# A change to a kernel

A Trainium2 kernel in raw Bass. Each change is traced through the code before it is run; then its result is given, and at the end why.

## The inputs

From the reference program:

~~~python
D_MODEL = 1024
BATCH = 1
SEQ = 512
DEPTH = 2
CHUNK = 64
N_META = 16
Q_BLOCK = 128
N_MIXERS = 3
NEG_INF = -1e30
REL_BUCKETS = 32
REL_MAX_DIST = 128
REL_HEADS = 16
D_FF = 2816
A_HEADS = 8
A_HD = 64
A_VD = 2 * A_HD
B_HEADS = 16
B_Q_RANK = 256
B_KV_RANK = 256
B_VD = 64
IDX_HEADS = 8
IDX_DIM = 64
TOPK_MAX = 256
C_Q_HEADS = 16
C_KV_HEADS = 2
C_GROUP = C_Q_HEADS // C_KV_HEADS
C_HD = 64
WINDOW = 128
WINDOW_CHUNKS = -(-WINDOW // CHUNK)
C_BEHIND = WINDOW_CHUNKS * CHUNK
DEPTH_2 = 1
HEAD_DIM = 64
ATTN_PATTERNS = ((128, 1), (512, 4), (2048, 16))
N_PATTERNS = 3
HEADS_PER_PATTERN = 4
N_ATTN_HEADS = N_PATTERNS * HEADS_PER_PATTERN
ATTN_WIDTH = N_ATTN_HEADS * HEAD_DIM
ATTN_OUT_WIDTH = HEADS_PER_PATTERN * HEAD_DIM
N_KEYS = ATTN_PATTERNS[0][0] // ATTN_PATTERNS[0][1] + 1
REL_MAX_DIST_2 = 2048
SSM_GROUP = 16
SSM_STATE = 64
SSM_WIDTH = 512
SSM_GROUPS = SSM_WIDTH // SSM_GROUP
DT_MIN = 1e-3
DT_MAX = 1e-1
MEM_LEN = 256
XATTN_HEADS = 4
XATTN_HEAD_DIM = 128
def setup_inputs(seed=0):
    out = dict(first_inputs(seed))
    for name, value in second_inputs(seed + 1).items():
        if name != "x":
            out[name + "_2"] = value
    return out
def setup_inputs(seed=0):
    import zlib
    import numpy as np
    out = dict(_drawn_inputs(seed))
    spreads = {}
    factors = {'a_lambda': 3.415,
     'b_q_norm': 8.0,
     'ffn1_norm_2': 8.0,
     'mix_norm_2': 8.0,
     'ssm_a_re_2': 64.0,
     'ssm_a_im_2': 35.472,
     'ssm_log_dt_2': 41.12,
     'ssm_b_re_2': 52.808,
     'ssm_b_im_2': 50.616,
     'ssm_c_re_2': 51.896,
     'ssm_c_im_2': 50.04,
     'mem_norm_2': 8.0,
     'ffn2_norm_2': 24.288,
     'final_norm_2': 7.944,
     'rel_table_2': 3.618}
    for name, (base, spread) in spreads.items():
        noise = np.random.default_rng([zlib.crc32(name.encode()), seed]).standard_normal(out[name].shape)
        drawn = base * np.exp(spread * noise) if base else spread * noise
        out[name] = __import__('jax').numpy.asarray(drawn.astype(out[name].dtype))
    for name, factor in factors.items():
        out[name] = (out[name] * factor).astype(out[name].dtype)
    return out
~~~

## The kernel

This version passes the check below. Parts that the changes do not touch are left out, as marked.

~~~python
import math
from contextlib import ExitStack
import numpy as np
import concourse.bass as bass
from concourse import mybir
F32 = mybir.dt.float32
F32R = mybir.dt.float32r
I32 = mybir.dt.int32
ALU = mybir.AluOpType
ACT = mybir.ActivationFunctionType
AX = mybir.AxisListType
P = 128
D = 1024
KC = D // P
META = 16
SEQ = 512
TOK = META + SEQ
CHUNK = 64
F_FF = 2816
FC = F_FF // P
HEADS = 16
BUCKETS = 32
# ... lines 23 to 38 left out
BIAS_LEN = TOK + P - 1
# ... lines 40 to 43 left out
def folded(ap, n):
    return ap.rearrange("p (a c) -> p a c", a=len(split_tokens(n)))
def build(nc, x_t, meta_t, mem_t, bias_onehot, dil_onehot, rel_bias, dil_table, gains, wi, wo, w_out,
# ... lines 47 to 49 left out
    with top:
        def sb(ctx, name, shape, dt=F32):
            return ctx.enter_context(nc.sbuf_tensor(name, shape, dt))
        retired = []
        def sems(ctx, names):
            got = [ctx.enter_context(nc.semaphore(n)) for n in names.split()]
            with nc.Block() as block:
                @block.gpsimd
                def _(pool):
                    for s in retired:
                        pool.sem_clear(s)
                    for s in got:
                        pool.sem_inc(s, 1)
            retired.clear()
            ctx.callback(retired.extend, got)
            return got
        acc = top.enter_context(nc.psum_tensor("acc", [P, 8, 512], F32))
        h = sb(top, "h", [P, KC, TOK])
        ident = sb(top, "ident", [P, P])
        ones = sb(top, "ones", [P, P])
        ones64 = sb(top, "ones64", [P, P])
        gain = sb(top, "gain", [P, 11, KC])
        eps_t = sb(top, "eps_t", [P, 1])
# ... lines 73 to 77 left out
        bias_there = top.enter_context(nc.semaphore("bias_there"))
        dil_there = top.enter_context(nc.semaphore("dil_there"))
        with ExitStack() as st:
# ... lines 81 to 90 left out
            with nc.Block() as block:
                @block.sync
                def _(sp):
# ... lines 94 to 106 left out
                    sp.dma_start(near_rows, bass.AP(dil_dram.tensor, 0, [[DIL_LEN, SLOTS], [0, P], [1, D0]])
                                 ).then_inc(dil_there, 16)
                    for g in range(2):
                        sp.dma_start(wide_rows[g], bass.AP(dil_dram.tensor, (4 + 4 * g) * DIL_LEN + D0 + g * D1,
                                                           [[DIL_LEN, SLOTS], [0, P], [1, D1]])
                                     ).then_inc(dil_there, 16)
                    sp.wait_ge(moved, 49)
                @block.gpsimd
                def _(pool):
                    pool.memset(ones[:, :], 1.0)
                    pool.memset(eps_t[:, :], EPS)
                    pool.memset(ident[:, :], 0.0).then_inc(zeroed, 1)
                    pool.wait_ge(zeroed, 2)
                    pool.affine_select(out=ident[:, :], in_=ident[:, :], compare_op=ALU.not_equal, fill=1.0,
                                       base=0, pattern=[[-1, P]], channel_multiplier=1)
                @block.vector
                def _(dve):
# ... lines 124 to 128 left out
                    for n, (a, w) in enumerate(cuts_b):
                        dve.wait_ge(vec_mm, 1 + n + 1)
                        dve.tensor_copy(bias_v[:, a:a + w], acc[0:HEADS, n, 0:w]).then_inc(vec_ev, 1)
                    for n, (a, w) in enumerate(cuts_d):
# ... lines 133 to 135 left out
                def _(pe):
                    pe.wait_ge(loaded, 65)
                    pe.wait_ge(filled, 2)
                    for n, (a, w) in enumerate(cuts_b):
                        pe.matmul(acc[0:HEADS, n, 0:w], table[:, :], onehot[:, a:a + w],
                                  start=True, stop=True).then_inc(vec_mm, 1)
                    for n, (a, w) in enumerate(cuts_d):
                        pe.matmul(acc[0:12, len(cuts_b) + n, 0:w], d_table[:, :], d_onehot[:, a:a + w],
                                  start=True, stop=True).then_inc(vec_mm, 1)
        def norm_stage(g, tag, src, at, n, dst=None, hi=None, lo=None, chunks=KC):
            with ExitStack() as st:
                sq = sb(st, tag + "sq", [P, 2, n])
                std = sb(st, tag + "std", [P, n])
                rstd = sb(st, tag + "rstd", [P, n])
                y = sb(st, tag + "y", [P, 2, n]) if dst is None else None
                squared, summed, rooted, normed, rounded, halved = sems(
                    st, " ".join(tag + s for s in ("squared", "summed", "rooted", "normed", "rounded", "halved")))
                pieces = split_tokens(n)
                wide = n // len(pieces)
                with nc.Block() as block:
                    @block.scalar
                    def _(act):
                        for c in range(chunks):
                            if c >= 2:
                                act.wait_ge(summed, 1 + c - 1)
                            act.activation(sq[:, c % 2, :], src[:, c, at:at + n], ACT.Square).then_inc(squared, 1)
                        act.wait_ge(summed, 1 + chunks)
                        act.activation(folded(std[:, :], n), acc[:, 0:len(pieces), 0:wide], ACT.Sqrt,
                                       scale=1.0 / (chunks * P), bias=eps_t[:, :]).then_inc(rooted, 1)
                        if dst is None:
                            for c in range(chunks):
                                act.wait_ge(normed, 1 + c + 1)
                                act.activation(hi[:, c, :], y[:, c % 2, :], ACT.Copy).then_inc(rounded, 1)
                    @block.tensor
                    def _(pe):
                        for c in range(chunks):
                            pe.wait_ge(squared, 1 + c + 1)
                            for b, (a, w) in enumerate(pieces):
                                last = pe.matmul(acc[:, b, 0:w], ones[:, :], sq[:, c % 2, a:a + w],
                                                 start=c == 0, stop=c == chunks - 1)
                            last.then_inc(summed, 1)
                    @block.vector
                    def _(dve):
                        dve.wait_ge(rooted, 2)
                        dve.reciprocal(rstd[:, :], std[:, :])
                        dve.drain()
                        for c in range(chunks):
                            if dst is not None:
                                dve.scalar_tensor_tensor(dst[:, c, :], src[:, c, at:at + n], gain[:, g, c:c + 1],
                                                         rstd[:, :], ALU.mult, ALU.mult)
                                continue
                            if c >= 2:
                                dve.wait_ge(halved, 1 + c - 1)
                            dve.scalar_tensor_tensor(y[:, c % 2, :], src[:, c, at:at + n], gain[:, g, c:c + 1],
                                                     rstd[:, :], ALU.mult, ALU.mult).then_inc(normed, 1)
                            if c >= 1:
                                dve.wait_ge(rounded, 1 + c)
                                dve.tensor_tensor(lo[:, c - 1, :], y[:, (c - 1) % 2, :],
                                                  hi[:, c - 1, :].bitcast(F32), ALU.subtract).then_inc(halved, 1)
                        if dst is None:
                            c = chunks - 1
                            dve.wait_ge(rounded, 1 + chunks)
                            dve.tensor_tensor(lo[:, c, :], y[:, c % 2, :], hi[:, c, :].bitcast(F32),
                                              ALU.subtract).then_inc(halved, 1)
        def ffn_stage(layer, g, tag, at, n):
            pieces = split_tokens(n)
# ... lines 202 to 368 stand in the diff
                w = sb(st, tag + "w", [P, 2, KC * P])
                w0, w1, mm, added = sems(st, " ".join(tag + s for s in "w0 w1 mm added".split()))
                landed = [w0, w1]
                with nc.Block() as block:
                    @block.sync
                    def _(sp):
                        for b in range(2):
                            sp.dma_start(w[:, b, :], w_dram[b]).then_inc(landed[b], 16)
                        with sp.Fori(0, KC // 2 - 1) as i:
                            for b in range(2):
                                sp.wait_ge(mm, 1 + 2 * i + b + 1)
                                sp.dma_start(w[:, b, :], w_dram[bass.ds(2 * i + b + 2, 1)].rearrange(
                                    "a p n -> p (a n)")).then_inc(landed[b], 16)
                    @block.tensor
                    def _(pe):
                        with pe.Fori(0, KC // 2) as i:
                            for b in range(2):
                                pe.wait_ge(landed[b], 1 + 16 * (i + 1))
                                pe.wait_ge(added, 1 + 2 * i + b)
                                for q, (t0, wd) in enumerate(pieces):
                                    for k in range(KC):
                                        last = pe.matmul(acc[:, 2 * b + q, 0:wd], w[:, b, k * P:(k + 1) * P],
                                                         src[:, k, t0:t0 + wd], start=k == 0, stop=k == KC - 1)
                                last.then_inc(mm, 1)
                    @block.vector
                    def _(dve):
                        dve.sem_inc(added, 1)
                        with dve.Fori(0, KC // 2) as i:
                            for b in range(2):
                                dve.wait_ge(mm, 1 + 2 * i + b + 1)
                                for q, (t0, wd) in enumerate(pieces):
                                    hv = h[:, bass.ds(2 * i + b, 1), at + t0:at + t0 + wd].rearrange(
                                        "p o c -> p (o c)")
                                    last = dve.tensor_tensor(hv, acc[:, 2 * b + q, 0:wd], hv, ALU.add)
                                last.then_inc(added, 1)
        def load_bias(block_eng, bw, sem_):
            block_eng.wait_ge(bias_there, 16)
            block_eng.dma_start(bw[:, :, :], bass.AP(bias_rows.tensor, P - 1,
# ... lines 407 to 413 left out
        def diff_stage():
            tiles = [META_TILE] + REAL_TILES
            NT = len(tiles)
            with ExitStack() as st:
                xn = sb(st, "a_xn", [P, KC, TOK])
                norm_stage(1, "a_n_", h, 0, TOK, dst=xn)
# ... lines 420 to 423 left out
        def diff_heads(st, xn, o, tiles, NT):
# ... lines 425 to 427 left out
            sq = sb(st, "a_sq", [P, 2, TOK])
            std = sb(st, "a_std", [P, 2, TOK])
            rstd = sb(st, "a_rstd", [P, 2, TOK])
# ... lines 431 to 446 left out
            (c_in, c_bw, c_dot, c_exp, landed, proj, squared, summed, rooted, qk_ready, v_ready, scored, logits,
             expd, weighed, turned, pt_ready, pv_mm, oh_part, oh_sq, oh_sum, oh_root, o_done) = sems(
# ... lines 449 to 451 left out
            wv = w[:, :].rearrange("p (k c) -> p k c", k=KC)
            pieces = split_tokens(TOK)
            np_ = len(pieces)
            wide = TOK // np_
            flat = acc[:, :, :].rearrange("p b c -> p (b c)")
            BANK = 512
            with nc.Block() as block:
                @block.sync
                def _(sp):
                    sp.dma_start(lam_in[:, :, :], bass.AP(a_lambda.tensor, 0, [[0, P], [64, 4], [1, 64]])
                                 ).then_inc(c_in, 16)
                    sp.dma_start(g_qk[:, :], a_qk_gain).then_inc(c_in, 16)
                    sp.dma_start(g_sub[:, :], a_subln).then_inc(c_in, 16)
                    sp.dma_start(w[:, :], a_qkv[0]).then_inc(landed, 16)
                    load_bias(sp, bw, c_bw)
                    with sp.Fori(1, A_HEADS) as hd:
                        sp.wait_ge(proj, 1 + 3 * hd)
                        sp.dma_start(w[:, :], a_qkv[bass.ds(hd, 1)].rearrange("a p n -> p (a n)")
                                     ).then_inc(landed, 16)
# ... lines 471 to 534 left out
                def _(act):
                    act.wait_ge(c_dot, 2)
                    act.activation(lam_exp[:, :], lam_dot[:, :], ACT.Exp).then_inc(c_exp, 1)
                    def exps(hd, t):
# ... lines 539 to 541 left out
                        for m in range(2):
                            last = act.activation(e[0:P, m, 0:keys], lg[0:P, m, 0:keys], ACT.Exp,
                                                  bias=nmx[0:P, m:m + 1], accum_out=den[0:P, m:m + 1])
                        last.then_inc(expd, 1)
                    with act.Fori(0, A_HEADS) as hd:
# ... lines 547 to 554 left out
                        for s in range(2):
                            act.wait_ge(summed, 1 + 2 * hd + s + 1)
                            act.wait_ge(o_done, 1 + hd)
                            act.activation(folded(std[:, s, :], TOK), acc[:, 6:6 + np_, 0:wide], ACT.Sqrt,
                                           scale=1.0 / 64, bias=eps_t[:, :]).then_inc(rooted, 1)
# ... lines 560 to 576 left out
                        act.activation(folded(std[:, 0, :], TOK), acc[:, 6:6 + np_, 0:wide], ACT.Sqrt,
                                       scale=1.0 / P, bias=eps_t[:, :]).then_inc(oh_root, 1)
# ... lines 579 to 660 left out
        def latents(st, xn, qn, ckv, ckv_t, g_lat, kidx, widx, qidx):
# ... lines 662 to 664 left out
            sq = sb(st, "b_sq", [P, 5, TOK])
            std = sb(st, "b_std", [P, 3, TOK])
            rstd = sb(st, "b_rstd", [P, 3, TOK])
# ... lines 668 to 670 left out
            pieces = split_tokens(TOK)
            np_ = len(pieces)
            wide = TOK // np_
# ... lines 674 to 676 left out
            raw = [(0, 0, SEQ, P), (1, 1, SEQ, P), (2, 2, TOK, P), (3, 4, TOK, P), (None, 6, TOK, 64)]
# ... lines 678 to 681 left out
            with nc.Block() as block:
                @block.sync
                def _(sp):
                    sp.dma_start(g_lat[:, :, :], b_gains).then_inc(landed, 16)
                    sp.dma_start(w[:, :, :], b_in.rearrange("c p n -> p c n")).then_inc(landed, 16)
                    sp.dma_start(w_i[:, :], b_idx).then_inc(landed, 16)
                    sp.dma_start(w_q[:, :], b_qidx).then_inc(landed, 16)
# ... lines 689 to 734 left out
                def _(act):
# ... lines 736 to 741 left out
                    for n, (bank, toks, rows, width) in enumerate(
# ... lines 743 to 745 left out
                        act.activation(folded(std[0:rows, n, 0:toks], toks),
                                       acc[0:rows, bank:bank + len(cut), 0:toks // len(cut)], ACT.Sqrt,
                                       scale=1.0 / width, bias=eps_t[0:rows, :]).then_inc(rooted, 1)
# ... lines 749 to 756 left out
                def _(dve):
# ... lines 758 to 762 left out
                    for n, (toks, rows) in enumerate(((SEQ, P), (TOK, P), (TOK, 64))):
# ... lines 764 to 766 left out
                        if n < 2:
                            to = (qn, ckv)[n]
# ... lines 769 to 796 left out
                def _(act):
                    for n, (i, hd) in enumerate(jobs):
                        keys = META + (i + 1) * P
                        act.wait_ge(scored, 1 + n + 1)
                        if n >= 2:
                            act.wait_ge(added, 1 + n - 1)
                        act.activation(act_r[:, n % 2, 0:keys], flat[:, 1024 * (n % 4):1024 * (n % 4) + keys],
                                       ACT.Relu, scale=64 ** -0.5).then_inc(relued, 1)
# ... lines 805 to 832 left out
        def latent_heads(st, qn, ckv, ckv_t, mb, g_lat, mix):
# ... lines 834 to 836 left out
            sq = sb(st, "l_sq", [P, 2, SEQ])
            std = sb(st, "l_std", [P, SEQ])
            rstd = sb(st, "l_rstd", [P, SEQ])
# ... lines 840 to 851 left out
            landed = [w0, w1]
# ... lines 853 to 856 left out
            with nc.Block() as block:
# ... lines 858 to 872 left out
                def _(pe):
# ... lines 874 to 882 left out
                    with pe.Fori(0, B_HEADS // 2) as i:
                        for u in range(2):
                            hd = 2 * i + u
                            wv = w[:, u, :].rearrange("p (k c) -> p k c", k=2)
# ... lines 887 to 930 left out
                def _(act):
                    def exps(hd, t):
# ... lines 933 to 936 left out
                        act.activation(e[:, t % 2, 0:keys], lg[:, t % 2, 0:keys], ACT.Exp,
                                       bias=nmx[:, t % 2:t % 2 + 1], accum_out=den[:, t % 2:t % 2 + 1]
                                       ).then_inc(expd, 1)
                    with act.Fori(0, B_HEADS // 2) as i:
                        for u in range(2):
# ... lines 942 to 945 left out
                            act.activation(std[:, :], acc[:, 2, :], ACT.Sqrt, scale=1.0 / RANK,
                                           bias=eps_t[:, :]).then_inc(rooted, 1)
# ... lines 948 to 1064 left out
                def _(act):
                    with act.Fori(0, 4) as c:
                        for j in range(4):
                            act.wait_ge(bu_mm, 1 + 4 * c + j + 1)
                            act.wait_ge(scanned, 1 + 4 * c + j)
                            act.activation(xa[:, j % 2, :, PAD:], acc[:, 2 * (j % 2):2 * (j % 2) + 2, :],
                                           ACT.Copy).then_inc(bu_ready, 1)
                    for c in range(4):
                        act.wait_ge(y_pre, 1 + c + 1)
                        act.activation(yg[:, c, :], yg[:, c, :], ACT.Gelu_apprx_tanh)
# ... lines 1075 to 1108 left out
        def scan_operands(st, xn, u, b_t, c_t, pw, d, STEPS):
# ... lines 1110 to 1124 left out
            with nc.Block() as block:
                @block.sync
                def _(sp):
                    sp.dma_start(a[:, :, :], s_a).then_inc(c_in, 16)
                    sp.dma_start(b_in_[:, :, :, :], s_b).then_inc(c_in, 16)
                    sp.dma_start(c_in_[:, :, :, :], s_c).then_inc(c_in, 16)
                    sp.dma_start(d[:, :], s_d).then_inc(c_in, 16)
                    sp.dma_start(w[:, :, :], s_u.rearrange("c p n -> p c n")).then_inc(c_in, 16)
                @block.gpsimd
                def _(pool):
                    pool.memset(groups[:, :], 1.0).then_inc(shape, 1)
                    pool.wait_ge(shape, 2)
                    pool.affine_select(out=groups[:, :], in_=groups[:, :], compare_op=ALU.is_ge, fill=0.0, base=0,
                                       pattern=[[-16, 8]], channel_multiplier=1).then_inc(shape, 1)
                    pool.wait_ge(shape, 3)
                    pool.affine_select(out=groups[:, :], in_=groups[:, :], compare_op=ALU.is_ge, fill=0.0, base=15,
                                       pattern=[[16, 8]], channel_multiplier=-1).then_inc(shape, 1)
# ... lines 1142 to 1181 left out
                def _(dve):
# ... lines 1183 to 1194 left out
                    def rounded(to, x, times):
# ... lines 1196 to 1278 left out
        def dilated_stage(st, xn, at_):
            QKW, NEAR = KC * 384, SEQ + 3
# ... lines 1281 to 1296 left out
            landed = [w0, w1]
            flat = acc[:, :, :].rearrange("p b c -> p (b c)")
            BANK, WIDE = 512, SEQ + 2 * P
            with nc.Block() as block:
# ... lines 1301 to 1316 left out
                def _(pe):
# ... lines 1318 to 1324 left out
                    with pe.Fori(0, SLOTS // 2) as i:
                        for s in range(2):
                            hd = 2 * i + s
                            wq = w[:, s, 0:QKW].rearrange("p (k c) -> p k c", k=KC)
                            wv = w[:, s, QKW:].rearrange("p (k c) -> p k c", k=KC)
# ... lines 1330 to 1435 left out
        def memory_stage(st, xn, xa):
# ... lines 1437 to 1453 left out
                def _(sp):
                    sp.dma_start(mem[:, :, :], mem_t).then_inc(c_mem, 16)
                    sp.wait_ge(c_mem, 17)
            norm_stage(10, "x_n_", mem, 0, MEM, dst=mn)
            with nc.Block() as block:
                @block.sync
                def _(sp):
                    sp.dma_start(w[:, :, :].rearrange("p s n -> p (s n)"), x_qkv[0]).then_inc(landed, 16)
                    with sp.Fori(1, 4) as hd:
                        sp.wait_ge(proj, 1 + 3 * hd)
                        sp.dma_start(w[:, :, :].rearrange("p s n -> p (s n)"),
                                     x_qkv[bass.ds(hd, 1)].rearrange("a p n -> p (a n)")).then_inc(landed, 16)
# ... lines 1466 to 1525 left out
                def _(dve):
# ... lines 1527 to 1532 left out
                    with dve.Fori(0, 4) as hd:
# ... lines 1534 to 1538 left out
                        for t in range(4):
# ... lines 1540 to 1542 left out
                            dve.reciprocal(rden[:, t % 2:t % 2 + 1], den[:, t % 2:t % 2 + 1])
# ... lines 1544 to 1549 left out
        def merge_stage(st, xn, yg, at_, xa, m):
# ... lines 1551 to 1555 left out
            part = sb(st, "g_part", [P, 3, SEQ])
            w0, w1, mm, gated, used, merged = sems(st, "g_w0 g_w1 g_mm g_gated g_used g_merged")
            landed = [w0, w1]
            SIG = (0, 1, 2, 4)
            with nc.Block() as block:
                @block.sync
                def _(sp):
                    for b in range(2):
                        sp.dma_start(w[:, b, :], merge_w[b]).then_inc(landed[b], 16)
                    with sp.Fori(0, KC // 2 - 1) as i:
                        for b in range(2):
                            sp.wait_ge(mm, 1 + NG * (2 * i + b + 1))
                            sp.dma_start(w[:, b, :], merge_w[bass.ds(2 * i + b + 2, 1)].rearrange(
                                "a p n -> p (a n)")).then_inc(landed[b], 16)
                @block.tensor
                def _(pe):
                    with pe.Fori(0, KC // 2) as i:
                        for b in range(2):
                            c = 2 * i + b
                            pe.wait_ge(landed[b], 1 + 16 * (i + 1))
                            at0 = 0
                            for g, (src, n) in enumerate(groups):
# ... lines 1578 to 1584 left out
                                last.then_inc(mm, 1)
                                at0 += n * P
                @block.scalar
                def _(act):
                    with act.Fori(0, KC) as c:
                        act.wait_ge(merged, 1 + c)
                        for n, g in enumerate(SIG):
                            act.wait_ge(mm, 1 + NG * c + g + 1)
                            act.activation(sig[:, n, :], acc[:, g, :], ACT.Sigmoid).then_inc(gated, 1)
                @block.vector
                def _(dve):
                    with dve.Fori(0, KC) as c:
                        for n, (g, s) in enumerate(((3, 3), (5, 1), (6, 2))):
                            dve.wait_ge(mm, 1 + NG * c + g + 1)
                            if n == 0:
                                dve.wait_ge(gated, 1 + 4 * c + 4)
                            dve.tensor_tensor(part[:, n, :], acc[:, g, :], sig[:, s, :], ALU.mult).then_inc(used, 1)
                        dve.drain()
                        dve.tensor_tensor(part[:, 0, :], part[:, 0, :], sig[:, 0, :], ALU.mult)
                        dve.tensor_tensor(part[:, 1, :], part[:, 1, :], part[:, 2, :], ALU.add)
                        dve.drain()
                        dve.tensor_tensor(m[:, bass.ds(c, 1), :].rearrange("p a c -> p (a c)"), part[:, 0, :],
                                          part[:, 1, :], ALU.add).then_inc(merged, 1)
                        dve.drain()
        stages = [
            lambda: ffn_stage(0, 0, "fa_", 0, TOK),
            lambda: diff_stage(),
            lambda: ffn_stage(1, 2, "fb_", 0, TOK),
            lambda: ffn_stage(2, 3, "fc_", 0, TOK),
            lambda: dsa_stage(),
            lambda: ffn_stage(3, 5, "fd_", META, SEQ),
            lambda: ffn_stage(4, 6, "fe_", META, SEQ),
            lambda: mixer_stage(),
            lambda: ffn_stage(5, 8, "ff_", META, SEQ),
        ]
        for n_, s_ in enumerate(stages):
            if first <= n_ < upto:
                s_()
        with ExitStack() as st:
            y = sb(st, "y_out", [P, KC, SEQ])
            if upto == 99:
                norm_stage(9, "fin_", h, META, SEQ, dst=y)
            done, = sems(st, "out_done")
            with nc.Block() as block:
                @block.sync
# ... lines 1630 to 1635 stand in the diff
        out[b if m else rows - 1, x] = 1.0
    return out
def two_sided_bucket(rel):
    half, exact, n = BUCKETS // 2, BUCKETS // 4, np.abs(rel)
    large = exact + (np.log(np.maximum(n, 1).astype(np.float32) / exact)
                     / math.log(128 / exact) * (half - exact)).astype(np.int32)
    return np.where(rel > 0, half, 0) + np.where(n < exact, n, np.minimum(large, half - 1))
def causal_bucket(dist):
    exact = BUCKETS // 2
    large = exact + (np.log(np.maximum(dist, 1).astype(np.float32) / exact) / np.log(2048 / exact)
                     * (BUCKETS - exact)).astype(np.int32)
    return np.where(dist < exact, dist, np.minimum(large, BUCKETS - 1)).astype(np.int32)
def bias_constants():
    rel = np.arange(BIAS_LEN) - (TOK - 1)
    bias = one_hot(two_sided_bucket(rel), np.ones(BIAS_LEN, bool), BUCKETS)
    z0 = np.arange(D0) - (SEQ - 1)
    z1 = np.arange(D1) - (P - 1)
    near = (z0 <= 0) & (z0 >= -128)
    mid = z1 <= 0
# ... lines 1655 to 1658 left out
    return bias, dil
def kernel(**inputs):
# ... lines 1661 to 1667 left out
    return _np.ascontiguousarray(y.transpose(1, 0, 2).reshape(D, SEQ).T)[None]
def arrays_of(_np, i):
# ... lines 1670 to 1680 left out
    wi = _np.stack([_np.stack([w.reshape(KC, P, 2, FC, P)[:, :, :, f].transpose(1, 0, 2, 3).reshape(P, -1)
                               for f in range(FC)]) for w in wi_s])
    wo = _np.stack([w.reshape(2, FC // 2, P, KC, P).transpose(3, 0, 2, 1, 4).reshape(2 * KC, P, -1)
# ... lines 1684 to 1689 left out
    a_qkv = tiles(a, [_np.concatenate([span(s * D + hd * P, P) for s in range(3)]) for hd in range(A_HEADS)])
# ... lines 1691 to 1702 left out
    st = lambda v: v.reshape(SC, P).T
# ... lines 1704 to 1747 left out
~~~

## The check

Each version is built for the chip and then run in the instruction-level simulator with its race detector on. The run must end, and the outputs must be finite and agree with the reference within bounds. A version can fail by a data race, a semaphore race, a deadlock, NaN or inf, wrong values, a read of memory that it has not written, or a refusal by the build. The simulator fills memory that was never written with NaN and refuses most reads of bytes that still belong to an earlier tile.

## Change 1, to the kernel above

~~~diff
--- before.py
+++ after.py
@@ -202,167 +202,192 @@
             np_ = len(pieces)
             wide = n // np_
             HF = FC // 2
+            UP, DN = KC * 2 * P, HF * P
             with ExitStack() as st:
                 xh = sb(st, tag + "xh", [P, KC, n], F32R)
                 xl = sb(st, tag + "xl", [P, KC, n], F32R)
-                norm_stage(g, tag + "n_", h, at, n, hi=xh, lo=xl)
                 gh = sb(st, tag + "gh", [P, FC, n], F32R)
                 gl = sb(st, tag + "gl", [P, FC, n], F32R)
-                raw = sb(st, tag + "raw", [P, 2, KC * 2 * P])
-                wh = sb(st, tag + "wh", [P, 2, KC * 2 * P], F32R)
-                wl = sb(st, tag + "wl", [P, 2, KC * 2 * P], F32R)
+                raw = sb(st, tag + "raw", [P, 2, UP])
+                wh = sb(st, tag + "wh", [P, 2, UP], F32R)
+                wl = sb(st, tag + "wl", [P, 2, UP], F32R)
+                sq = sb(st, tag + "sq", [P, 2, n])
+                rstd = sb(st, tag + "rstd", [P, n])
                 silu = sb(st, tag + "silu", [P, n])
                 prod = sb(st, tag + "prod", [P, n])
-                w0, w1, up_hi, up_lo, up_mm, up_silu, up_prod, up_gh, up_gl = sems(
-                    st, " ".join(tag + s for s in "w0 w1 hi lo mm silu_ prod_ gh_ gl_".split()))
-                up_w = [w0, w1]
+                y = (silu, prod)
+                (w0, w1, rounded, split, sq_a, sq_d, summed, rooted, normed, x_hi, x_lo, up_mm, up_silu, up_prod,
+                 g_hi, g_lo, dn_mm, dn_h) = sems(
+                    st, " ".join(tag + s for s in "w0 w1 rounded split sq_a sq_d summed rooted normed x_hi x_lo "
+                                                  "up_mm up_silu up_prod g_hi g_lo dn_mm dn_h".split()))
+                landed = [w0, w1]
                 with nc.Block() as block:
                     @block.sync
                     def _(sp):
                         for b in range(2):
-                            sp.dma_start(raw[:, b, :], wi[layer, b]).then_inc(up_w[b], 16)
+                            sp.dma_start(raw[:, b, :], wi[layer, b]).then_inc(landed[b], 16)
                         with sp.Fori(0, FC // 2 - 1) as i:
                             for b in range(2):
-                                sp.wait_ge(up_lo, 1 + 2 * i + b + 1)
+                                sp.wait_ge(split, 1 + 2 * i + b + 1)
                                 sp.dma_start(raw[:, b, :], wi[layer, bass.ds(2 * i + b + 2, 1)].rearrange(
-                                    "a p n -> p (a n)")).then_inc(up_w[b], 16)
+                                    "a p n -> p (a n)")).then_inc(landed[b], 16)
+                        with sp.Fori(0, KC) as c:
+                            for b in range(2):
+                                sp.wait_ge(split, 1 + FC - 1 + 2 * c + b)
+                                sp.dma_start(raw[:, b, 0:DN], wo[layer, bass.ds(2 * c + b, 1)].rearrange(
+                                    "a p n -> p (a n)")).then_inc(landed[b], 16)
                     @block.tensor
                     def _(pe):
-                        with pe.Fori(0, FC // 2) as i:
+                        for c in range(KC):
+                            pe.wait_ge((sq_a, sq_d)[c % 2], 1 + c // 2 + 1)
+                            for b, (a, w) in enumerate(pieces):
+                                last = pe.matmul(acc[:, b, 0:w], ones[:, :], sq[:, c % 2, a:a + w],
+                                                 start=c == 0, stop=c == KC - 1)
+                            last.then_inc(summed, 1)
+                        def up_group(b, a, first):
+                            wv = wh[:, b, :].rearrange("p (k a c) -> p k a c", k=KC, a=2)
+                            lv = wl[:, b, :].rearrange("p (k a c) -> p k a c", k=KC, a=2)
+                            for k in range(KC):
+                                if first and a == 0:
+                                    pe.wait_ge(x_lo, 1 + k + 1)
+                                for x, part in ((wv, xh), (wv, xl), (lv, xh)):
+                                    for q, (t0, w) in enumerate(pieces):
+                                        last = pe.matmul(acc[:, 4 * b + 2 * a + q, 0:w], x[:, k, a, :],
+                                                         part[:, k, t0:t0 + w],
+                                                         start=k == 0 and part is xh and x is wv,
+                                                         stop=k == KC - 1 and x is lv)
+                            return last
+                        def up_chunk(i, b, first=False):
+                            pe.wait_ge(split, 1 + 2 * i + b + 1)
+                            if first:
+                                pe.wait_ge(rooted, 2)
+                            else:
+                                pe.wait_ge(up_prod, 1 + 2 * i + b)
+                            for a in range(2):
+                                last = up_group(b, a, first)
+                            last.then_inc(up_mm, 1)
+                        up_chunk(0, 0, True)
+                        up_chunk(0, 1)
+                        with pe.Fori(1, FC // 2) as i:
                             for b in range(2):
-                                pe.wait_ge(up_lo, 1 + 2 * i + b + 1)
-                                pe.wait_ge(up_prod, 1 + 2 * i + b)
-                                wv = wh[:, b, :].rearrange("p (k a c) -> p k a c", k=KC, a=2)
-                                lv = wl[:, b, :].rearrange("p (k a c) -> p k a c", k=KC, a=2)
-                                for a in range(2):
-                                    for q, (t0, w) in enumerate(pieces):
-                                        to = acc[:, 4 * b + 2 * a + q, 0:w]
-                                        for k in range(KC):
-                                            pe.matmul(to, wv[:, k, a, :], xh[:, k, t0:t0 + w],
-                                                      start=k == 0, stop=False)
-                                            pe.matmul(to, wv[:, k, a, :], xl[:, k, t0:t0 + w],
-                                                      start=False, stop=False)
-                                            last = pe.matmul(to, lv[:, k, a, :], xh[:, k, t0:t0 + w],
-                                                             start=False, stop=k == KC - 1)
-                                last.then_inc(up_mm, 1)
+                                up_chunk(i, b)
+                        pe.wait_ge(up_prod, 1 + FC)
+                        with pe.Fori(0, KC // 2) as i:
+                            for u in range(2):
+                                pe.wait_ge(dn_h, 1 + 2 * i + u)
+                                for b in range(2):
+                                    pe.wait_ge(split, 1 + FC + 4 * i + 2 * u + b + 1)
+                                    if u == 0:
+                                        pe.wait_ge(g_lo, 1 + HF * (b + 1))
+                                    for f in range(HF):
+                                        fs = slice(f * P, f * P + P)
+                                        for x, part in ((wh, gh), (wh, gl), (wl, gh)):
+                                            for q, (t0, w) in enumerate(pieces):
+                                                last = pe.matmul(
+                                                    acc[:, 2 * u + q, 0:w], x[:, b, fs],
+                                                    part[:, b * HF + f, t0:t0 + w],
+                                                    start=b == 0 and f == 0 and x is wh and part is gh,
+                                                    stop=b == 1 and f == HF - 1 and x is wl)
+                                    last.then_inc(dn_mm, 1)
                     @block.scalar
                     def _(act):
-                        def chunk(i, b, more):
+                        def round_weights(b, n_, count):
+                            act.wait_ge(landed[b], 1 + 16 * count)
+                            act.activation(wh[:, b, 0:n_], raw[:, b, 0:n_], ACT.Copy).then_inc(rounded, 1)
+                        for c in range(0, KC, 2):
+                            if c >= 2:
+                                act.wait_ge(summed, 1 + c - 1)
+                            act.activation(sq[:, 0, :], h[:, c, at:at + n], ACT.Square).then_inc(sq_a, 1)
+                        for b in range(2):
+                            round_weights(b, UP, 1)
+                        act.wait_ge(summed, 1 + KC)
+                        act.activation(folded(rstd[:, :], n), acc[:, 0:np_, 0:wide], ACT.Sqrt,
+                                       scale=1.0 / D, bias=eps_t[:, :]).then_inc(rooted, 1)
+                        for c in range(KC):
+                            act.wait_ge(normed, 1 + c + 1)
+                            act.activation(xh[:, c, :], y[c % 2][:, :], ACT.Copy).then_inc(x_hi, 1)
+                        def chunk(i, b, size, count):
                             act.wait_ge(up_mm, 1 + 2 * i + b + 1)
-                            if more:
-                                act.wait_ge(up_w[b], 1 + 16 * (i + 2))
-                                act.activation(wh[:, b, :], raw[:, b, :], ACT.Copy).then_inc(up_hi, 1)
+                            round_weights(b, size, count)
                             act.wait_ge(up_prod, 1 + 2 * i + b + 1)
                             act.activation(folded(silu[:, :], n), acc[:, 4 * b:4 * b + np_, 0:wide],
                                            ACT.Silu).then_inc(up_silu, 1)
                             act.wait_ge(up_prod, 1 + 2 * i + b + 2)
                             act.activation(gh[:, bass.ds(2 * i + b, 1), :].rearrange("p a c -> p (a c)"),
-                                           prod[:, :], ACT.Copy).then_inc(up_gh, 1)
-                        for b in range(2):
-                            act.wait_ge(up_w[b], 17)
-                            act.activation(wh[:, b, :], raw[:, b, :], ACT.Copy).then_inc(up_hi, 1)
+                                           prod[:, :], ACT.Copy).then_inc(g_hi, 1)
+                        act.wait_ge(x_lo, 1 + KC)
                         with act.Fori(0, FC // 2 - 1) as i:
-                            chunk(i, 0, True)
-                            chunk(i, 1, True)
-                        chunk(FC // 2 - 1, 0, False)
-                        chunk(FC // 2 - 1, 1, False)
+                            chunk(i, 0, UP, i + 2)
+                            chunk(i, 1, UP, i + 2)
+                        chunk(FC // 2 - 1, 0, DN, FC // 2 + 1)
+                        chunk(FC // 2 - 1, 1, DN, FC // 2 + 1)
+                        with act.Fori(0, KC - 1) as c:
+                            for b in range(2):
+                                act.wait_ge(dn_mm, 1 + 2 * c + b + 1)
+                                round_weights(b, DN, FC // 2 + 2 + c)
                     @block.vector
                     def _(dve):
-                        def split_weights(b):
-                            dve.tensor_tensor(wl[:, b, :], raw[:, b, :], wh[:, b, :].bitcast(F32),
-                                              ALU.subtract).then_inc(up_lo, 1)
-                        def chunk(i, b, more):
-                            if more:
-                                dve.wait_ge(up_hi, 1 + 2 * i + b + 3)
-                                split_weights(b)
+                        def split_weights(b, n_, count):
+                            dve.wait_ge(rounded, 1 + count + 1)
+                            dve.tensor_tensor(wl[:, b, 0:n_], raw[:, b, 0:n_], wh[:, b, 0:n_].bitcast(F32),
+                                              ALU.subtract).then_inc(split, 1)
+                        def rest_of_x(c):
+                            dve.wait_ge(x_hi, 1 + c + 1)
+                            dve.tensor_tensor(xl[:, c, :], y[c % 2][:, :], xh[:, c, :].bitcast(F32),
+                                              ALU.subtract).then_inc(x_lo, 1)
+                        dve.sem_inc(up_prod, 1)
+                        dve.sem_inc(dn_h, 1)
+                        for c in range(1, KC, 2):
+                            if c >= 3:
+                                dve.wait_ge(summed, 1 + c - 1)
+                            dve.tensor_tensor(sq[:, 1, :], h[:, c, at:at + n], h[:, c, at:at + n],
+                                              ALU.mult).then_inc(sq_d, 1)
+                        split_weights(0, UP, 0)
+                        split_weights(1, UP, 1)
+                        dve.wait_ge(rooted, 2)
+                        dve.reciprocal(rstd[:, :], rstd[:, :])
+                        dve.drain()
+                        for c in range(KC):
+                            if c >= 2:
+                                dve.wait_ge(x_lo, 1 + c - 1)
+                            dve.scalar_tensor_tensor(y[c % 2][:, :], h[:, c, at:at + n], gain[:, g, c:c + 1],
+                                                     rstd[:, :], ALU.mult, ALU.mult).then_inc(normed, 1)
+                            if c >= 1:
+                                rest_of_x(c - 1)
+                        rest_of_x(KC - 1)
+                        def chunk(i, b, size):
+                            split_weights(b, size, 2 * i + b + 2)
                             dve.wait_ge(up_silu, 1 + 2 * i + b + 1)
-                            dve.wait_ge(up_gl, 1 + 2 * i + b)
+                            dve.wait_ge(g_lo, 1 + 2 * i + b)
                             dve.tensor_tensor(folded(prod[:, :], n), folded(silu[:, :], n),
                                               acc[:, 4 * b + 2:4 * b + 2 + np_, 0:wide],
                                               ALU.mult).then_inc(up_prod, 1)
-                            dve.wait_ge(up_gh, 1 + 2 * i + b + 1)
+                            dve.wait_ge(g_hi, 1 + 2 * i + b + 1)
                             gf = bass.ds(2 * i + b, 1)
                             dve.tensor_tensor(gl[:, gf, :].rearrange("p a c -> p (a c)"), prod[:, :],
                                               gh[:, gf, :].rearrange("p a c -> p (a c)").bitcast(F32),
-                                              ALU.subtract).then_inc(up_gl, 1)
-                        dve.sem_inc(up_prod, 1)
-                        for b in range(2):
-                            dve.wait_ge(up_hi, 1 + b + 1)
-                            split_weights(b)
+                                              ALU.subtract).then_inc(g_lo, 1)
+                        dve.wait_ge(x_lo, 1 + KC)
                         with dve.Fori(0, FC // 2 - 1) as i:
-                            chunk(i, 0, True)
-                            chunk(i, 1, True)
-                        chunk(FC // 2 - 1, 0, False)
-                        chunk(FC // 2 - 1, 1, False)
-                w0, w1, dn_hi, dn_lo, dn_mm, dn_h = sems(
-                    st, " ".join(tag + s for s in "dw0 dw1 dhi dlo dmm dh".split()))
-                dn_w = [w0, w1]
-                DN = HF * P
-                with nc.Block() as block:
-                    @block.sync
-                    def _(sp):
-                        for b in range(2):
-                            sp.dma_start(raw[:, b, 0:DN], wo[layer, b]).then_inc(dn_w[b], 16)
-                        with sp.Fori(0, KC - 1) as c:
-                            for b in range(2):
-                                sp.wait_ge(dn_lo, 1 + 2 * c + b + 1)
-                                sp.dma_start(raw[:, b, 0:DN], wo[layer, bass.ds(2 * c + b + 2, 1)].rearrange(
-                                    "a p n -> p (a n)")).then_inc(dn_w[b], 16)
-                    @block.tensor
-                    def _(pe):
-                        with pe.Fori(0, KC // 2) as i:
-                            for u in range(2):
-                                pe.wait_ge(dn_h, 1 + 2 * i + u)
+                            chunk(i, 0, UP)
+                            chunk(i, 1, UP)
+                        chunk(FC // 2 - 1, 0, DN)
+                        chunk(FC // 2 - 1, 1, DN)
+                        def add(c, u, more):
+                            if more:
                                 for b in range(2):
-                                    pe.wait_ge(dn_lo, 1 + 4 * i + 2 * u + b + 1)
-                                    for q, (t0, w) in enumerate(pieces):
-                                        to = acc[:, 2 * u + q, 0:w]
-                                        for f in range(HF):
-                                            fs = slice(f * P, f * P + P)
-                                            pe.matmul(to, wh[:, b, fs], gh[:, b * HF + f, t0:t0 + w],
-                                                      start=b == 0 and f == 0, stop=False)
-                                            pe.matmul(to, wh[:, b, fs], gl[:, b * HF + f, t0:t0 + w],
-                                                      start=False, stop=False)
-                                            last = pe.matmul(to, wl[:, b, fs], gh[:, b * HF + f, t0:t0 + w],
-                                                             start=False, stop=b == 1 and f == HF - 1)
-                                    last.then_inc(dn_mm, 1)
-                    @block.scalar
-                    def _(act):
-                        for b in range(2):
-                            act.wait_ge(dn_w[b], 17)
-                            act.activation(wh[:, b, 0:DN], raw[:, b, 0:DN], ACT.Copy).then_inc(dn_hi, 1)
-                        with act.Fori(0, KC - 1) as c:
-                            for b in range(2):
-                                act.wait_ge(dn_w[b], 1 + 16 * (c + 2))
-                                act.wait_ge(dn_mm, 1 + 2 * c + b + 1)
-                                act.activation(wh[:, b, 0:DN], raw[:, b, 0:DN], ACT.Copy).then_inc(dn_hi, 1)
-                    @block.vector
-                    def _(dve):
-                        def split_weights(b):
-                            dve.tensor_tensor(wl[:, b, 0:DN], raw[:, b, 0:DN], wh[:, b, 0:DN].bitcast(F32),
-                                              ALU.subtract).then_inc(dn_lo, 1)
-                        def add(c, u):
+                                    split_weights(b, DN, FC + 2 * c + b + 2)
                             dve.wait_ge(dn_mm, 1 + 2 * c + 2)
                             for q, (t0, w) in enumerate(pieces):
                                 hv = h[:, bass.ds(c, 1), at + t0:at + t0 + w].rearrange("p o c -> p (o c)")
                                 last = dve.scalar_tensor_tensor(hv, acc[:, 2 * u + q, 0:w], 0.5, hv,
                                                                 ALU.mult, ALU.add)
                             last.then_inc(dn_h, 1)
-                        def chunk(c, u, more):
-                            if more:
-                                for b in range(2):
-                                    dve.wait_ge(dn_hi, 1 + 2 * c + b + 3)
-                                    split_weights(b)
-                            add(c, u)
-                        dve.sem_inc(dn_h, 1)
-                        for b in range(2):
-                            dve.wait_ge(dn_hi, 1 + b + 1)
-                            split_weights(b)
                         with dve.Fori(0, KC // 2 - 1) as i:
-                            chunk(2 * i, 0, True)
-                            chunk(2 * i + 1, 1, True)
-                        chunk(KC - 2, 0, True)
-                        chunk(KC - 1, 1, False)
+                            add(2 * i, 0, True)
+                            add(2 * i + 1, 1, True)
+                        add(KC - 2, 0, True)
+                        add(KC - 1, 1, False)
         def project_stage(w_dram, tag, src, at, n):
             pieces = split_tokens(n)
             with ExitStack() as st:
@@ -1630,6 +1655,8 @@
                 def _(sp):
                     sp.dma_start(out, y[:, :, :] if upto == 99 else h[:, :, META:TOK]).then_inc(done, 16)
                     sp.wait_ge(done, 17)
+                    sp.wait_ge(bias_there, 16)
+                    sp.wait_ge(dil_there, 48)
 def one_hot(rel, mask, rows):
     out = np.zeros((rows, len(rel)), np.float32)
     for x, (b, m) in enumerate(zip(rel, mask)):
~~~

### Trace

1. Diff in order.
 - Allocation: `UP, DN`; new `sq` [P,2,n] and `rstd` [P,n]; `silu` and `prod` double as `y`; the `norm_stage` call goes.
 - Semaphores: one `sems` call with 18 names replaces three calls.
 - Sync: up and down loads in one stream on `landed`, paced by `split`.
 - PE: norm sums in banks 0-1, up groups in 4b+2a+q, down groups in 2u+q, contraction loop now outside the piece loop.
 - ACT: even squares, rounding, Sqrt, `xh`, Silu, `gh`.
 - DVE: odd squares, splits, reciprocal, `y`, `xl`, `prod`, `gl`, residual adds.
 - Tail: waits on `bias_there` 16 and `dil_there` 48.

2. Space at n=528. `xh`+`xl` 33792; `gh`+`gl` 92928; `raw`,`wh`,`wl` 49152; `sq` 4224; `rstd`,`silu`,`prod` 6336. Stage sum: 186432. Printed residents: `h` 16896, three squares 1536, `gain` 352, `eps_t` 4, giving 205220. The Trainium skill's SBUF page gives about 208 KiB usable, 212992 bytes. About 7.7 KB remains; lines 73-77 are left out and no overflow can be shown. Growth over the old peak is 6336.

3. Does the norm handshake hold? Every `sems` semaphore starts at 1. ACT at c=2 waits `summed` 2, so sum 0 has left slot 0; at c=6 it waits 6, sums 0..4. DVE at c=3 waits 3, sums 0 and 1, freeing slot 1; at c=7 it waits 7, sums 0..5. PE at c=7 waits `sq_d` 1+3+1=5, exactly the fourth odd square. PE at c=6 waits `sq_a` 5 likewise. No queue waits for work behind its own wait.

4. Do sums in banks 0-1 meet chunk 0? `pe.wait_ge(rooted, 2)` follows the Sqrt that reads both banks. Chunk 1 takes banks 4-7, which the norm never touches; its wait `up_prod` 2 is met by `dve.sem_inc(up_prod, 1)`. Bank sharing is closed by `rooted`.

5. x production. DVE waits `rooted`, reciprocates `rstd` in place, and `dve.drain()` separates it from the readers. At c=2 it waits `x_lo` 2, meaning the remainder for c=0 has finished with `silu`; that remainder itself waited `x_hi`, so ACT's read is finished too. At c=7, `x_lo` 7 means c=0..5. `rest_of_x(c)` waits `x_hi` 1+c+1, which ACT raises only after `normed`, so the DVE read of its own `y` is semaphore-ordered. PE chunk 0 waits `x_lo` 1+k+1 for each k in the a=0 half; a=1 comes after all eight.

6. Could Silu or the first product overwrite a live `y`? Both ACT and DVE execute `wait_ge(x_lo, 1 + KC)` = 9 before the chunk loops. That covers c=6 in `silu` and c=7 in `prod`.

7. Accumulation flags. In an up group the order is (wv,xh),(wv,xl),(lv,xh), pieces inside. `start` is true only for k=0 with wv and xh, once per q; `stop` only for k=7 with lv. Each q has its own bank, so one start cannot clear the other group's written-bits, by the PSUM page's bank-wide zero region. In down, start needs b=0,f=0,wh,gh; stop needs b=1,f=10,wl. Again once per bank.

8. Up weights. Round index j+2 happens in ACT chunk j after `up_mm` 2+j. DVE split j+2 waits `rounded` 1+(j+2)+1. Chunk 0: split 2 waits 4, after the initial 1 plus three rounds. Chunk 10: split 12 waits 14. Chunk 21: split 23 waits 25. PE chunk j waits `split` 2+j. `wh` and `wl` are therefore both free of PE before rewriting.

9. Loads across the joint. Sync's last up trip i=9 waits `split` 20 and 21. Down c=0 waits 22 and 23: splits 0..20 and 0..21 complete, so each `raw` slot is drained. c=1,b=0 waits 24, split 22 done. c=7,b=1 waits 37, split 35 done. ACT's landed counts: up slot b has 11 loads; chunks 20 and 21 ask for 12; down trip c=0 asks for 13, c=6 asks for 19, and 11+8=19 loads exist. Each load waits for its slot's prior one to be consumed, so two DMAs never share a counter in flight.

10. Is there a cycle at the joint? ACT chunk 20 wants load 12 of slot 0, needing split 20, made in DVE chunk 18. Slot 1 needs split 21, made in chunk 19. Neither depends on ACT's current position.

11. PSUM at the joint. `pe.wait_ge(up_prod, 1 + FC)` is 23: initial 1, `sem_inc` 1, 21 products, so chunks 0..20 are read. Chunk 21 still lives in banks 4-7; down uses 0-3 only. Product 20 also implies its Silu read ended.

12. Down operands. c=0 waits `g_lo` 12 for gh/gl 0..10, then 23 for 11..21. Split waits: 1+22+0+1=24 is index 22, the first down split. ACT rounds 24..37 after `dn_mm` 2c+b+2; DVE `add(c)` splits 22+2c+b+2, for c=0..6 giving 24..37. The rounds and splits end together. PE at c waits `dn_h` 1+c; after the `sem_inc` and adds 0..c-2 the value is exactly 1+c, so banks 2u are read. Last add c=7 waits `dn_mm` 17, from 16 increments.

13. Chunk semaphores. ACT waits `up_prod` 2+j before overwriting `silu` and 3+j before reading `prod`; DVE waits `g_lo` 1+j before overwriting `prod`. `g_hi` 2+j implies ACT's read. The residual write to `h` lies after all its square and norm readers through `summed` and `normed` chains.

14. Operands and tail. DVE square takes two SBUF inputs at the same start partition; ACT and DVE may read PSUM. `dil_there` gets 16+2·16=48 in printed lines. The `bias_there` increment is in omitted lines, but `load_bias` already waits on 16, so it must arrive.

15. Weighing. The riskiest new access is down's first write to banks 0-3 alongside chunk 21; it is closed by `up_prod` 23 and the bank split. Reuse of `raw` at the joint closes with `split` 22 and 23. Remaining doubt is the unseen resident bytes. The forecast is that the version passes.

Verdict before the run: it passes the check (chance of passing: 88 in 100).

### Result

The version passed the check.

## Why change 1 passed

A near version failed with a data race:

~~~text
PsumBankConflict: PSUM bank conflict (core 0): PE WRITE(acc) and the earlier Activation READ(acc) both use PSUM bank 0, partitions 0-31, and nothing orders them: the earlier instruction is Activation instruction #77 and engine PE is only synchronized with Activation instructions through #76.
Prior Instruction I-1058 : ACT Activation wait:S[fa_up_prod]>=22 out=[dt.float32@fa_silu_set:[[528, 128], [1, 528]]] in=[dt.float32@acc_set:[[4096, 128], [512, 2], [1, 264]], 0, 1, 0] func=ActivationFunctionType.Silu  update:S[fa_up_silu]++1
[cut]
~~~

From that version to this one:

~~~diff
--- before.py
+++ after.py
@@ -272,4 +272,5 @@
                             for b in range(2):
                                 up_chunk(i, b)
+                        pe.wait_ge(up_prod, 1 + FC)
                         with pe.Fori(0, KC // 2) as i:
                             for u in range(2):
@@ -1655,4 +1656,6 @@
                     sp.dma_start(out, y[:, :, :] if upto == 99 else h[:, :, META:TOK]).then_inc(done, 16)
                     sp.wait_ge(done, 17)
+                    sp.wait_ge(bias_there, 16)
+                    sp.wait_ge(dil_there, 48)
 def one_hot(rel, mask, rows):
     out = np.zeros((rows, len(rel)), np.float32)
~~~

Down chunks write `acc[:, 2 * u + q, 0:w]`, banks 0 to 3, the banks that up chunk 20 (i=10, b=0) used. `pe.wait_ge(up_prod, 1 + FC)` keeps that reuse right. It asks for 23: the initial 1, the `sem_inc`, and products 0 to 20. Product 20 reads banks 2 and 3 and follows its `up_silu` wait, so the Silu read of banks 0 and 1 has ended too. Chunk 21 sits in banks 4 to 7, which down never uses.

The near version lacks this line. PE's last `up_prod` wait is then 1+21=22, which covers products 0 to 19 only. The first down wait on `split`, 24, needs round 22, and ACT issues that round before Silu 20; `g_lo` 12 is far older.

The message fits: the ACT read waits `fa_up_prod` >= 22, which is Silu 20, and PE is synchronized only through #76, likely that round, while the Silu is #77. The checker's message decides the case: PE and ACT share bank 0 with nothing ordering them. The PSUM page of the Trainium skill calls such an overlap a hardware error. The tail waits bear on neither bank nor `up_prod`.

The trace in hindsight. The forecast was right. Step 11 decided it, and step 15 named the same access as the riskiest: 1 + 1 + 21 = 23 leaves chunk 20 read and only banks 4-7 live. Recounted and agreeing: 186432 and 205220 bytes, `rounded` 25 for split 23, `split` 37 for the last load, 19 loads per slot, and `dn_mm` 17. Step 2 left the unseen resident bytes open, and the pass settles that they fit. Step 14 inferred the `bias_there` increment from `load_bias`, its own lines being left out; the completed run settles that 16 arrives.

To carry over. When two blocks are merged into one stream and the second reuses the PSUM banks of the first, count whether the new writer's waits cover the last reader of each reused bank. A wait met by an instruction issued before that read on the reader's engine does not cover it.
